# A change to a kernel

A Trainium2 kernel in raw Bass. Each change is traced through the code before it is run; then its result is given, and at the end why.

## The inputs

From the reference program:

~~~python
D_MODEL = 1024
BATCH = 1
SEQ = 512
DEPTH = 2
DEC_BATCH = 1
DEC_SEQ = 32
PAST_LEN = 512
CHUNK = 64
N_MIXERS = 2
N_GLA = (DEPTH + 1) // 2
N_DIFF = DEPTH // 2
GLA_HEADS = 4
GLA_DK = D_MODEL // 2 // GLA_HEADS
GLA_DV = D_MODEL // GLA_HEADS
GLA_RANK = 16
GLA_TAU = 16.0
GLA_IN = 2 * GLA_HEADS * GLA_DK + 2 * GLA_HEADS * GLA_DV + GLA_RANK
DIFF_HEADS = D_MODEL // 128
DIFF_HD = 64
DIFF_DV = 2 * DIFF_HD
DIFF_IN = DIFF_HEADS * (4 * DIFF_HD + DIFF_DV)
Q_BLOCK = 128
D_FF = 2816
CONV_W = 3
EPS = 1e-6
kernel_name = 'hybrid_gla_diffattn_convffn_stream_step'
~~~

The reference program's inputs, by name, type and shape:

~~~text
x_prompt: float32 [1, 512, 1024]
x_sample: float32 [1, 32, 1024]
state_gla: float32 [1, 1, 4, 128, 256]
cache_diff_k: float32 [1, 1, 512, 8, 2, 64]
cache_diff_v: float32 [1, 1, 512, 8, 128]
state_ffn_conv: float32 [2, 1, 2, 5632]
c_prompt: float32 [1, 1024]
c_sample: float32 [1, 1024]
norm_mix: float32 [2, 1024]
norm_ffn: float32 [2, 1024]
w_ada: float32 [2, 1024, 6144]
b_ada: float32 [2, 6144]
gla_w_in: float32 [1, 1024, 3088]
gla_w_alpha: float32 [1, 16, 512]
gla_b_alpha: float32 [1, 512]
gla_norm: float32 [1, 256]
gla_w_out: float32 [1, 1024, 1024]
diff_w_in: float32 [1, 1024, 3072]
diff_q_norm: float32 [1, 64]
diff_k_norm: float32 [1, 64]
diff_lambda: float32 [1, 4, 64]
diff_norm: float32 [1, 128]
diff_w_out: float32 [1, 1024, 1024]
ffn_w_in: float32 [2, 1024, 5632]
ffn_conv_w: float32 [2, 3, 5632]
ffn_conv_b: float32 [2, 5632]
ffn_w_out: float32 [2, 2816, 1024]
~~~

## The kernel

This version passes the check below. Parts that the changes do not touch are left out, as marked.

~~~python
import math
from contextlib import ExitStack
import concourse.bass as bass
from concourse import mybir
F32 = mybir.dt.float32
F32R = mybir.dt.float32r
BF16 = mybir.dt.bfloat16
U32 = mybir.dt.uint32
ALU = mybir.AluOpType
ACT = mybir.ActivationFunctionType
AX_X = mybir.AxisListType.X
P = 128
EPS = 1e-6
TAU = 16.0
CHUNK = 64
# ... lines 16 to 19 left out
T = TP + TS
# ... lines 21 to 26 left out
NCH = TP // CHUNK
# ... lines 28 to 34 left out
DH, HD = 8, 64
EV = 2 * HD
NPAIR = DH // 2
SCALE = HD ** -0.5
# ... lines 39 to 73 left out
def stream_blocks():
    out = [("qk", 0), ("v", 0), ("qk", 1), ("v", 1), ("r", 0), ("qk", 2), ("v", 2), ("r", 1), ("qk", 3), ("v", 3), ("r", 2), ("r", 3)]
    out += [("gout", b) for b in range(4)] + ffn_blocks(0)
    for p in range(NPAIR):
        out += [("dk", p), ("dq", p), ("dv", p)]
    return out + [("doutA", b) for b in range(4)] + [("doutB", 0)] + ffn_blocks(1)
BL = stream_blocks()
BN = {name: n for n, name in enumerate(BL)}
NB = len(BL)
ROW_KINDS = ("v", "dv")
ACT_KINDS = ("qk", "r", "up", "dq", "dk")
# ... lines 85 to 87 left out
PAIRS = [(("gout", 2), ("gout", 3)), (("down", 0, 3, 2), ("down", 0, 3, 3)), (("dk", 0), ("dq", 0))]
# ... lines 89 to 94 left out
for _b, _name in enumerate(BL):
    if _name[0] in ROW_KINDS:
        UNITS += [(_b, r, None) for r in range(NR)]
    elif _name[0] == "doutB":
        UNITS += [(_b, m, half) for half in range(2) for m in range(KT)]
    elif _name in PAIR_OF:
        UNITS += [(n, t, half) for half in range(2) for n in (_b, _b + 1) for t in range(2)]
    elif _name not in PAIR_OF.values():
        UNITS += [(_b, t, half) for t in range(2) for half in range(2)]
BU = [sorted((u for u in range(len(UNITS)) if UNITS[u][0] == n), key=lambda u: (UNITS[u][1], UNITS[u][2] or 0)) for n in range(NB)]
FIRST_U, LAST_U = [min(us) for us in BU], [max(us) for us in BU]
def unit_at(name, t, half):
    return BU[BN[name]][2 * t + half]
def place_units():
    bank, prev = [], []
    last, counts, small = {}, {True: 0, False: 0}, 0
    for u, (n, t, half) in enumerate(UNITS):
# ... lines 112 to 115 left out
        elif kind == "up" and BL[n][2:] == (0, 2):
            b = (4, 5, 7, 6)[u - FIRST_U[n]]
        elif BL[n] in KMAJOR:
            b = u - FIRST_U[n]
        elif kind in ("qk", "v", "r", "dq", "dk", "dv", "doutA"):
# ... lines 121 to 128 left out
    for n, name in enumerate(BL):
        if name[0] == "up" and name in PAIRED:
            us = BU[n] if name not in PAIR_OF else [BU[n][i] for i in (0, 2, 1, 3)]
        elif name in PAIR_OF:
            us = range(FIRST_U[n], FIRST_U[n] + 8)
        elif name in PAIRED:
# ... lines 135 to 142 left out
U_BANK, U_PREV, U_EVAC = place_units()
# ... lines 144 to 155 left out
PIECE_COLS = {None: slice(0, T), 0: slice(0, HALF), 1: slice(HALF, T)}
# ... lines 157 to 164 left out
pair_units = lambda name: list(range(FIRST_U[BN[name]], FIRST_U[BN[name]] + 8))
# ... lines 166 to 188 left out
def diff_fill(p):
    us = block_units(("dv", p))[2:]
    if p + 1 < NPAIR:
        us = us + block_units(("dk", p + 1)) + block_units(("dq", p + 1)) + block_units(("dv", p + 1))[:2]
# ... lines 193 to 198 left out
class Steps:
    def __init__(self, eng, sem):
        self.eng, self.sem, self.n = eng, sem, 0
    def then(self, ins):
        self.n += 1
        ins.then_inc(self.sem, 1)
        self.eng.wait_ge(self.sem, self.n)
def hybrid_stream_step(nc, A, O):
    ctx = ExitStack()
    with ctx:
        def sb(name, shape, dt=F32, c=ctx):
            return c.enter_context(nc.sbuf_tensor(name, shape, dt))
        def sem(name):
            return ctx.enter_context(nc.semaphore(name))
        ps = ctx.enter_context(nc.psum_tensor("ps", [P, 8, 512], F32))
# ... lines 214 to 236 left out
        g = ExitStack()
        oT = sb("oT", [P, KT, T], c=g)
        qk = sb("qk", [P, 2, 2, T], c=g)
        v_r = sb("v_r", [P, 2, NR, DV], c=g)
        rT = sb("rT", [P, 2, 2, T], c=g)
        qe = sb("qe", [P, 2, T], c=g)
        ke = sb("ke", [P, 2, T], c=g)
        kd = sb("kd", [P, 2, T], c=g)
        kd_r = sb("kd_r", [P, P * NPR], c=g)
        att = sb("att", [P, P * NPR], c=g)
        o_rows = sb("o_rows", [P, NR, DV], c=g)
        SB = sb("SB", [P, NCH - 1, DV], c=g)
        t1 = sb("t1", [P, T], c=g)
        bb = sb("bb", [P, T], c=g)
        S_in = sb("S_in", [P, 2, DV], c=g)
        S_out = sb("S_out", [P, 2, 2, DV], c=g)
        kd_s = sb("kd_s", [P, P], c=g)
        att_s = sb("att_s", [P, TS], c=g)
        alT = sb("alT", [HD + 2 * RANK + 1, HALF], c=g)
        w_alpha = sb("w_alpha", [HD + 2 * RANK + 1, NQ], c=g)
        aws = ExitStack()
        aw_hl = sb("aw_hl", [P, KT, 2 * RANK], F32R, c=aws)
        aws.close()
        h_smp = sb("h_smp", [P, KT, TS], c=g)
        scan0 = sb("scan0", [P, T], c=g)
        dec = sb("dec", [P, 2, NCH + 1], c=g)
        o_ss = sb("o_ss", [P, NR], c=g)
        o_rt = sb("o_rt", [P, NR], c=g)
        g.close()
        f = ExitStack()
        act_hi = sb("act_hi", [P, 2, CMAX, W], F32R, c=f)
        act_lo = sb("act_lo", [P, 2, CMAX, W], F32R, c=f)
        new_conv = sb("new_conv", [P, 2 * FT, 4], c=f)
        up = sb("up", [P, 2, W + 2], c=f)
        cv1 = sb("cv1", [P, 2, W], c=f)
        cv = sb("cv", [P, 2, 2, W], c=f)
        c_row = sb("c_row", [P, 2, DC], c=f)
        a_prod = sb("a_prod", [P, DC], c=f)
        f.close()
        d = ExitStack()
# ... lines 277 to 284 stand in the diff
        ort = sb("ort", [P, 2, 9], c=d)
        inv = sb("inv", [P, 4, 2], c=d)
        den = sb("den", [P, 2, 4], c=d)
        nmx = sb("nmx", [P, 2, 6], c=d)
        kcT = sb("kcT", [P, 2, 2, PAST], c=d)
        vc = sb("vc", [P, 2, NPAST, BC], c=d)
        kT = sb("kT", [P, 2, 2, T], c=d)
        qT = sb("qT", [P, 2, 2, T], c=d)
        sqq = sb("sqq", [P, 2, T], c=d)
        vd = sb("vd", [P, 2, NR, BC], c=d)
        aT = sb("aT", [P, 2, PAST], c=d)
        od_rows = sb("od_rows", [P, 2, NPR, BC], c=d)
        od_s = sb("od_s", [2 * TS, 2, EV], c=d)
        osq = sb("osq", [P, EV], c=d)
        vfs = sb("vfs", [2 * TS, 2, EV], c=d)
        h_smp2 = sb("h_smp2", [P, KT, TS], c=d)
        d.close()
        cpart = lambda name: cst[:, CST[name][0]:CST[name][0] + CST[name][1]]
        vpart = lambda name: vec[:, VEC[name][0]:VEC[name][0] + VEC[name][1]]
        ident, cmask, sel, bones, selm, fold, smask = (cpart(x) for x in ("ident", "cmask", "sel", "bones", "selm", "fold", "smask"))
        c_vec = vpart("c").rearrange("p (k g) -> p k g", g=2)
        norm_g = vpart("norm_g").rearrange("p (l k) -> p l k", k=KT)
        b_ada = vpart("b_ada").rearrange("p (l k) -> p l k", l=DEPTH)
        conv_c = vpart("conv").rearrange("p (a f) -> p a f", f=2 * FT)
        gla_g, d_gain, q_gain, k_gain = (vpart(x) for x in ("gla_g", "d_gain", "q_gain", "k_gain"))
        f32 = lambda ap: ap.bitcast(F32)
        pr = a_raw[:, :, 0:D].rearrange("p s (c n) -> p s c n", c=2)
        wblk = lambda t, s, kt: t[:, s, 0:kt * BC].rearrange("p (k c) -> p k c", c=BC)
        def w_parts(n):
            kt = block_kt(n)
            slot, at = hi_slot(n)
            return w_hi[:, slot, at:at + kt * BC].rearrange("p (k c) -> p k c", c=BC), wblk(w_lo, n % 3, kt)
        sq_flat = sq[:, :, :].rearrange("p a t -> p (a t)")
        c_gla = [a_part[:, :, :].rearrange("p a b -> p (a b)"), sq_flat[:, 0:D]]
        prod_gla = oT[:, KT - 2:KT, :].rearrange("p k t -> p (k t)")[:, 0:D]
        def product_at(i):
            b, c, _, _ = RIDER_AT[i]
            return b, slice(c, c + BC)
        score_bank = lambda gu: 2 + 2 * (gu % 2)
        vec_in, cst_in = sem("vec_in"), sem("cst_in")
        x_in = [sem("x_in%d" % i) for i in range(4)]
        pro_in = [sem("pro_in%d" % i) for i in range(8)]
        w_in = [sem("w_in%d" % i) for i in range(3)]
        a_in = [sem("a_in%d" % i) for i in range(2)]
        crow_in, crow_one, crow_ok, arow_ok, bias_ok = (sem(x) for x in ("crow_in", "crow_one", "crow_ok", "arow_ok", "bias_ok"))
        aw_in, gla_in, lam_loaded = sem("aw_in"), sem("gla_in"), sem("lam_loaded")
        s_in = [sem("s_in%d" % i) for i in range(2)]
        kc_in = [sem("kc_in%d" % i) for i in range(2)]
        out_done = sem("out_done")
        s_stored = [sem("s_stored%d" % i) for i in range(2)]
        k_stored = [sem("k_stored%d" % i) for i in range(2)]
        v_stored = [sem("v_stored%d" % i) for i in range(2)]
# ... lines 337 to 348 stand in the diff
        kd_turned, kd_out, att_ok, att_out = (sem(x) for x in ("kd_turned", "kd_out", "att_ok", "att_out"))
        u_ok, s_ok, o_ok, o_out, o_root, on_ok, on_turned, gated = (sem(x) for x in (
            "u_ok", "s_ok", "o_ok", "o_out", "o_root", "on_ok", "on_turned", "gated"))
        up_ok, conv_ok, silu_ok, prod_ok, act_hi_ok, act_ok = (sem(x) for x in (
            "up_ok", "conv_ok", "silu_ok", "prod_ok", "act_hi_ok", "act_ok"))
        lam_ok, lam_exp, lam_done = sem("lam_ok"), sem("lam_exp"), sem("lam_done")
        hsum_ok, hlog_ok, hinv_ok, heads_ok = (sem(x) for x in ("hsum_ok", "hlog_ok", "hinv_ok", "heads_ok"))
        sc_ok, mx_ok, p_ok, a_ok, a_turned, a_out, av_ok, av_out = (sem(x) for x in (
            "sc_ok", "mx_ok", "p_ok", "a_ok", "a_turned", "a_out", "av_ok", "av_out"))
        ort_ok, od_ok, od_turned, od_hi_ok, od_out = (sem(x) for x in ("ort_ok", "od_ok", "od_turned", "od_hi_ok", "od_out"))
        freed = lambda u: (evac_a if on_act(u) else evac_d, U_EVAC[u])
        block = ctx.enter_context(nc.Block())
        @block.sync
        def _(sp):
            def load(n):
                if n >= NB:
                    return
                if n >= 3:
                    sp.wait_ge(unit_done, LAST_U[n - 3] + 1)
                m = block_kt(n) * BC
                sp.dma_start(w_raw[:, n % 3, 0:m], A["wst"][n, :, 0:m]).then_inc(w_in[n % 3], 16)
            def ada_load(i):
                l, b = ADA_ORDER[i]
                sp.dma_start(a_pro[:, i, :, :], A["ada_w"][l, b].rearrange("p (k c) -> p k c", c=BC)).then_inc(pro_in[i], 16)
            def state_in(h):
                if h < GH:
                    if h >= 2:
                        sp.wait_ge(s_ok, 3 * (h - 2) + 3)
                    sp.dma_start(S_in[:, h % 2, :], A["state_gla"][:, h, :]).then_inc(s_in[h % 2], 16)
            def state_out(h):
                sp.wait_ge(s_ok, 3 * h + 3)
                for grp in range(2):
                    sp.dma_start(O[2 + grp][0, 0, h], S_out[:, h % 2, grp, :]).then_inc(s_stored[h % 2], 16)
            sp.dma_start(vec[:, :], A["vec"]).then_inc(vec_in, 16)
            sp.dma_start(cst[:, :], A["cst"]).then_inc(cst_in, 16)
            for i in range(4):
                sp.dma_start(xT[:, 2 * i:2 * i + 2, :], A["xT"][:, 2 * i:2 * i + 2, :]).then_inc(x_in[i], 16)
            load(0)
            sp.dma_start(aw[:, :, :], A["aw"]).then_inc(aw_in, 16)
# ... lines 388 to 394 left out
            for r in (0, HD):
# ... lines 396 to 430 left out
        def _(pool):
            pool.memset(ones[:, :], 1.0).then_inc(const_ok, 1)
            pool.memset(eps[:, :], EPS).then_inc(const_ok, 1)
# ... lines 434 to 446 left out
                        pool.wait_ge(xs_ok, XS_BASE[which])
                    else:
                        pool.wait_ge(acc_ok, acc_at(which, m, half) - 1)
                    first = sq[:, 0, c] if m == 1 else acc[:, c]
                    pool.tensor_tensor(acc[:, c], first, sq[:, m % 2, c], ALU.add).then_inc(acc_ok, 1)
            def cache_in(p):
                if p >= 2:
                    pool.wait_ge(av_ok, NU * (p - 2) + NU)
                pool.dma_start(kcT[:, p % 2], A["kcT"][:, 2 * p:2 * p + 2, :]).then_inc(kc_in[p % 2], 16)
                pool.dma_start(vc[:, p % 2], A["vc"][p]).then_inc(kc_in[p % 2], 16)
            def keys_out(p):
                pool.wait_ge(heads_ok, 6 * p + 3)
                pool.dma_start(O[4][:, 2 * p:2 * p + 2, :], kT[:, p % 2]).then_inc(k_stored[p % 2], 16)
            def values_out(p):
                pool.wait_ge(evac_d, U_EVAC[LAST_U[BN[("dv", p)]]])
                c = slice(p * BC, (p + 1) * BC)
                pool.dma_start(O[6].rearrange("(r p) e -> p r e", p=P)[:, :, c], vd[:, p % 2, 0:NPR, :]).then_inc(v_stored[p % 2], 16)
                pool.wait_ge(av_out, NU * p + NPR + 1)
                for j in range(2):
                    pool.dma_start(O[7][:, p * BC + j * EV:p * BC + (j + 1) * EV], vfs[j * TS:(j + 1) * TS, p % 2, :]).then_inc(v_stored[p % 2], 16)
            pool.wait_ge(ada_mm_ok, 8)
            row_load(0)
            pool.memset(alT[:, :], 1.0).then_inc(al_one, 1)
            pool.memset(att[:, :], 0.0).then_inc(att_zero, 1)
            pool.memset(att_s[:, :], 0.0).then_inc(att_zero, 1)
            pool.wait_ge(ada_sel_ok, 8)
            pool.wait_ge(h_ok, KT)
            for grp in range(2):
                pool.dma_start(c_gla[grp], A["c_row"][grp:grp + 1].partition_broadcast(P)).then_inc(crow_in, 16)
            for n in range(1, len(GLA_RIDERS)):
                row_load(n)
            pool.wait_ge(h_ok, 2 * KT)
            for i in range(2):
                pool.wait_ge(s_stored[i], 16 * GH)
            sum_tiles(1)
            pool.wait_ge(sums_ok, sums_at(1, 1))
            pool.dma_start(c_row[:, :, 0:D], A["c_row"].partition_broadcast(P)).then_inc(crow_in, 16)
            pool.memset(c_row[:, :, D:DC], 1.0).then_inc(crow_one, 1)
            for n in range(len(GLA_RIDERS), len(GLA_RIDERS) + len(FFN_RIDERS)):
# ... lines 486 to 496 stand in the diff
            for p in range(NPAIR):
                keys_out(p)
                if 1 <= p < NPAIR - 1:
                    cache_in(p + 1)
                values_out(p)
            pool.wait_ge(od_turned, 3 * NPAIR)
            for i in range(2):
                pool.wait_ge(v_stored[i], 24 * NPAIR)
            sum_tiles(3)
            pool.wait_ge(sums_ok, sums_at(3, 1))
            pool.dma_start(c_row[:, :, 0:D], A["c_row"].partition_broadcast(P)).then_inc(crow_in, 16)
            pool.memset(c_row[:, :, D:DC], 1.0).then_inc(crow_one, 1)
            for n in range(len(GLA_RIDERS) + len(FFN_RIDERS), len(ROW_RIDERS)):
                row_load(n)
        @block.tensor
        def _(pe):
            mm = pe.matmul
            def three(out, lhs_hi, lhs_lo, rhs_hi, rhs_lo, first, last):
                mm(out, lhs_hi, rhs_hi, start=first, stop=False)
                mm(out, lhs_hi, rhs_lo, start=False, stop=False)
                return mm(out, lhs_lo, rhs_hi, start=False, stop=last)
            def unit_terms(u, k):
                n, t, half = UNITS[u]
                kind = BL[n][0]
                hi, lo = w_parts(n)
                if kind == "doutB":
                    c, s = slice(t % 2 * P, (t % 2 + 1) * P), slice(half * HALF, (half + 1) * HALF)
                    w = 4 * k + t // 2
                    return (ps[:, U_BANK[u], 0:HALF], hi[:, w, c], lo[:, w, c], h_hi[:, KA + k, s], h_lo[:, KA + k, s])
                if kind in ROW_KINDS:
                    c0, m = RT[t]
                    return (ps[0:m, U_BANK[u], 0:BC], h_hi[:, k, c0:c0 + m], h_lo[:, k, c0:c0 + m], hi[:, k, :], lo[:, k, :])
                c = slice(t * P, (t + 1) * P)
                if kind == "down":
                    s = slice(0, HALF) if half == 0 else slice(HALF, W)
                    x_hi, x_lo = act_hi[:, BL[n][2] % 2, k, s], act_lo[:, BL[n][2] % 2, k, s]
                elif kind == "doutA":
                    s = slice(half * HALF, (half + 1) * HALF)
                    x_hi, x_lo = od_hi[:, k, s], od_lo[:, k, s]
                else:
                    s = slice(half * HALF, (half + 1) * HALF)
                    x_hi, x_lo = h_hi[:, k, s], h_lo[:, k, s]
                return (ps[:, U_BANK[u], 0:s.stop - s.start], hi[:, k, c], lo[:, k, c], x_hi, x_lo)
            def bank_free(u):
                if U_PREV[u] is not None:
                    pe.wait_ge(*freed(U_PREV[u]))
            def sample_rows(u):
                n = UNITS[u][0]
                x = h_smp if BL[n][0] == "v" else h_smp2
                pe.wait_ge(smp_ok, 1 if BL[n][0] == "v" else 2)
                for term, w in enumerate(w_parts(n)):
                    for k in range(KT):
                        j = k % 4
                        ins = mm(ps[TS * j:TS * (j + 1), U_BANK[u], 0:BC], x[:, k, :], f32(w[:, k, :]),
                                 start=(term == 0 and k < 4), stop=(term == 1 and k >= 4), skip_group_check=True)
# ... lines 552 to 584 left out
            def ada_mm(i):
# ... lines 586 to 590 left out
                for k in range(KT):
                    j = k % 4
                    ins = mm(ps[32 * j:32 * j + 32, b, c], c_st[:, k, :], src(k), start=(k < 4), stop=(k >= 4), skip_group_check=True)
                ins.then_inc(ada_mm_ok, 1)
            def ada_sel(i):
                pe.wait_ge(ada_part_ok, i + 1)
                _, _, b, c = RIDER_AT[i]
                for t in range(2):
                    ins = mm(ps[:, b, c + 2 * t:c + 2 * t + 2], a_part[:, i % 4, t * P:(t + 1) * P], sel[:, :], start=True, stop=True)
                ins.then_inc(ada_sel_ok, 1)
            def column_sums(src, first, last):
                for half in range(2):
                    ins = mm(ps[:, 4 + half, 0:HALF], ones[:, :], src[:, half * HALF:(half + 1) * HALF], start=first, stop=last)
                return ins
            def keep_warm(n, bank):
                for _ in range(n):
                    mm(ps[:, bank, 0:P], ident, ident, start=True, stop=True)
            def stats(which, half):
                c = PIECE_COLS[half]
                pe.wait_ge(acc_ok, acc_at(which, KT - 2, half))
                mm(ps[:, 4 + half, 0:HALF], ones[:, :], acc[:, c], start=True, stop=False)
                pe.wait_ge(sq_ok, sq_at(which, KT - 1, half))
                mm(ps[:, 4 + half, 0:HALF], ones[:, :], sq[:, (KT - 1) % 2, c], start=False, stop=True).then_inc(sums_ok, 1)
            def first_pair(which, name):
                us = pair_units(name)
                stage = (0, 2, 3, 4)[which]
                for half in range(2):
# ... lines 618 to 631 left out
                    elif which == 2:
# ... lines 633 to 637 left out
            def first_tile(k):
# ... lines 639 to 641 left out
                for half in range(2):
                    s = slice(half * HALF, (half + 1) * HALF)
                    mm(ps[0:2 * RANK, 4 + half, 0:HALF], aw_hl[:, k, :], h_hi[:, k, s], start=(k == 0), stop=False)
                    ins = mm(ps[0:2 * RANK, 4 + half, 0:HALF], aw_hl[:, k, :], h_lo[:, k, s], start=False, stop=(k == KT - 1))
                if k == KT - 1:
                    ins.then_inc(alow_ok, 1)
            pe.wait_ge(const_ok, 2)
            pe.wait_ge(warm_ok, 4)
            for n in WARM_COLS:
                for k in range(6):
                    mm(ps[:, 3, 0:n], h_lo[:, 0, k * 16:k * 16 + P], h_lo[:, 0, 0:n], start=True, stop=True)
# ... lines 653 to 679 left out
            def gate_logits(h):
                if h >= GH:
                    return
                if h == 0:
                    pe.wait_ge(gla_in, 48)
                    pe.wait_ge(alT_ok, 1)
                    for u in block_units(("qk", 0))[2:]:
                        pe.wait_ge(*freed(u))
                for half in range(2):
                    r = slice(half * HD, half * HD + 2 * RANK + 1)
                    ins = mm(ps[:, 2 + half, 0:HALF], w_alpha[r, h * DK:(h + 1) * DK], alT[r, :], start=True, stop=True)
                ins.then_inc(logit_ok, 1)
            def keys_and_scores(h):
# ... lines 693 to 698 left out
                for j in range(4):
                    ins = mm(ps[TS * j:TS * (j + 1), 6, 0:P], kd[:, s, TP:T], ident, start=True, stop=True)
                ins.then_inc(kd_turned, 1)
                for r in range(NPR):
                    c = slice(r * P, (r + 1) * P)
                    mm(ps[:, 3, c], ke[:, s, c], qe[:, s, c], start=True, stop=True)
                for j in range(4):
                    ins = mm(ps[TS * j:TS * (j + 1), 6, P:P + TS], ke[:, s, TP:T], qe[:, s, TP:T], start=True, stop=True)
                ins.then_inc(att_ok, 1)
            def state_terms(h, pair):
                s = h % 2
                if pair == 0:
                    pe.wait_ge(kd_out, h + 1)
                    pe.wait_ge(*freed(LAST_U[BN[("v", h)]]))
# ... lines 713 to 716 left out
                for r in (2 * pair, 2 * pair + 1):
                    for c in range(2):
                        e = slice(c * CHUNK, (c + 1) * CHUNK)
                        ins = mm(ps[:, 4 + c, (r % 2) * DV:(r % 2 + 1) * DV], kd_r[e, r * P:(r + 1) * P], v_r[e, s, r, :], start=True, stop=True)
                ins.then_inc(u_ok, 1)
            def outputs(h, r, b):
                s = h % 2
                if r < NPR:
                    mm(ps[:, b, 0:DV], att[:, r * P:(r + 1) * P], v_r[:, s, r, :], start=True, stop=False, skip_group_check=True)
                    for c in range(2):
                        n = 2 * r + c
                        if n:
                            ins = mm(ps[c * CHUNK:(c + 1) * CHUNK, b, 0:DV], qe[:, s, n * CHUNK:(n + 1) * CHUNK], SB[:, n - 1, :],
                                     start=False, stop=True, skip_group_check=True)
                else:
                    mm(ps[0:TS, b, 0:DV], att_s[:, :], v_r[:, s, NPR, :], start=True, stop=False, skip_group_check=True)
                    ins = mm(ps[0:TS, b, 0:DV], qe[:, s, TP:T], S_in[:, s, :], start=False, stop=True, skip_group_check=True)
# ... lines 734 to 741 left out
            def gla_slot(h):
                s = h % 2
                todo = iter(fill_units(h))
                def fill(step):
                    units([next(todo) for _ in range(GLA_STEPS[h][step])])
# ... lines 747 to 773 left out
                mm(ps[:, 3 if last else 4, 0:DV], kd_s[:, :], v_r[:, s, NPR, :], start=True, stop=True).then_inc(u_ok, 1)
# ... lines 775 to 790 left out
            us = pair_units(("gout", 2))
# ... lines 792 to 794 left out
            def ffn(l):
                for kind, c in FFN_ORDER:
                    if kind == "down":
                        pe.wait_ge(act_ok, l * FT + C0[c] + CH[c])
                    for b in range(CH[c] if kind == "up" else D // BC):
# ... lines 800 to 802 left out
                        elif name in PAIR_OF:
                            us = pair_units(name)
                            units(us[0:5])
                            stats(2, 0)
                            units(us[5:8])
                        elif name not in PAIRED:
                            units(block_units(name))
            ffn(0)
            def head_sums(p, idx):
                if p >= NPAIR:
                    return
                n, which, piece = 6 * p + idx, idx // 3, idx % 3
                src = (sq, sqq)[which]
                us = block_units((("dk", "dq")[which], p))
                pe.wait_ge(*freed(us[1 if piece == 0 else 3]))
                if p == 0 and idx < 5:
                    if idx >= 2:
                        pe.wait_ge(hlog_ok, idx - 1)
                else:
                    pe.wait_ge(hlog_ok, n)
                if idx == 0:
                    if p >= 2:
                        pe.wait_ge(od_out, 3 * (p - 1))
                rhs = src[:, piece, 0:TP] if piece < 2 else src[:, :, TP:T]
                mm(ps[:, head_bank(p, idx), 0:TP if piece < 2 else 2 * TS], bones, rhs, start=True, stop=True).then_inc(hsum_ok, 1)
            def turn_heads(p, part, bank):
                if part == 0:
                    pe.wait_ge(od_ok, p + 1)
                    pe.wait_ge(hlog_ok, min(6 * p + 12, 6 * NPAIR))
                elif bank == 7:
                    pe.wait_ge(od_out, 3 * p + part)
                if part < 2:
                    for r in range(NPR):
                        ins = pe.transpose(ps[:, bank, r * P:(r + 1) * P], od_rows[:, p % 2, r, part * EV:(part + 1) * EV], ident)
                else:
                    ins = pe.transpose(ps[:, bank, 0:2 * TS], od_s[:, p % 2, :], ident[0:2 * TS, 0:2 * TS])
                ins.then_inc(od_turned, 1)
            def scores(gu):
                p, i = divmod(gu, NU)
                if p >= NPAIR:
                    return
                j, r = UNIT_ORDER[i]
                s = p % 2
# ... lines 846 to 853 stand in the diff
                    for jj in range(2):
                        for c in range(2):
                            e = slice(c * HD, (c + 1) * HD)
                            q = 32 * (2 * jj + c)
                            mm(ps[q:q + TS, b, :], qT[e, s, jj, TP:T], kcT[e, s, jj, :], start=True, stop=True)
                    for jj in range(2):
                        for c in range(2):
                            e = slice(c * HD, (c + 1) * HD)
                            q = 32 * (2 * jj + c)
                            ins = mm(ps[q:q + TS, b + 1, 0:TS], qT[e, s, jj, TP:T], kT[e, s, jj, TP:T], start=True, stop=True)
# ... lines 864 to 875 stand in the diff
                j, r = UNIT_ORDER[i]
                s = gu % 2
                pe.wait_ge(a_ok, gu + 1)
                if gu:
                    pe.wait_ge(av_out, gu)
                if j is None:
                    keys = pr[:, s].rearrange("p c n -> p (c n)")
                    for b in range(NPAST):
                        mm(ps[:, 6, b * 2 * TS:(b + 1) * 2 * TS], keys[:, b * P:(b + 1) * P], selw[:, p % 2, :], start=True, stop=True)
                    for q in range(4):
                        ins = mm(ps[TS * q:TS * (q + 1), 6, NPAST * 2 * TS:(NPAST + 1) * 2 * TS], keys[:, PAST:PAST + TS], selw[:, p % 2, :],
                                 start=True, stop=True)
                else:
                    for b in range(r + 1):
                        ins = pe.transpose(ps[:, 6, b * P:(b + 1) * P], pr[:, s, 0, b * P:(b + 1) * P], ident)
                ins.then_inc(a_turned, 1)
            def values(gu):
                p, i = divmod(gu, NU)
                j, r = UNIT_ORDER[i]
                s = p % 2
                pe.wait_ge(a_out, gu + 1)
                if j in (None, 0):
                    pe.wait_ge(*freed(block_units(("dv", p))[r]))
                if j is None:
                    for b in range(NPAST + 1):
                        for jj in range(2):
                            e = slice(jj * EV, (jj + 1) * EV)
                            v = vc[:, s, b, e] if b < NPAST else vd[:, s, NPR, e]
                            ins = mm(ps[jj * TS:(jj + 1) * TS, 6, 0:EV], aT[:, gu % 2, b * 2 * TS + jj * TS:b * 2 * TS + (jj + 1) * TS], v,
                                     start=(b == 0), stop=(b == NPAST), skip_group_check=True)
                    for jj in range(2):
                        ins = mm(ps[jj * TS:(jj + 1) * TS, 6, EV:2 * EV], fold, vd[:, s, NPR, jj * EV:(jj + 1) * EV], start=True, stop=True,
                                 skip_group_check=True)
                else:
                    for b in range(r + 1):
                        ins = mm(ps[:, 6, 0:EV], aT[:, gu % 2, b * P:(b + 1) * P], vd[:, s, b, j * EV:(j + 1) * EV], start=(b == 0), stop=(b == r))
                ins.then_inc(av_ok, 1)
            first_pair(2, ("dk", 0))
            dv0 = block_units(("dv", 0))
# ... lines 915 to 952 left out
        def _(act):
            step = Steps(act, act_step)
# ... lines 955 to 964 left out
            def square(which, m, half=None):
                c = PIECE_COLS[half]
                if which:
                    act.wait_ge(evac_d, U_EVAC[square_unit(which, m, 1 if half is None else half)])
# ... lines 969 to 983 left out
            def root(which):
                act.wait_ge(sums_ok, which + 1)
                hv = acc[:, :].rearrange("p (a t) -> p a t", a=2)
                step.then(A_(hv, ps[:, 4:6, 0:HALF], ACT.Ln, bias=eps[:, :], scale=1.0 / D))
                A_(acc[:, :], acc[:, :], ACT.Exp, scale=-0.5).then_inc(rstd_ok, 1)
            def half_root(which, half):
                act.wait_ge(sums_ok, sums_at(which, half))
                c = PIECE_COLS[half]
                step.then(A_(acc[:, c], ps[:, 4 + half, 0:HALF], ACT.Ln, bias=eps[:, :], scale=1.0 / D))
                A_(acc[:, c], acc[:, c], ACT.Exp, scale=-0.5).then_inc(rstd_ok, 1)
            def half_modulated(which, half, ks):
                l, sub = which // 2, which % 2
                for k in ks:
                    act.wait_ge(xs_ok, XS_BASE[which] + KT * half + k + 1)
                    for grp, c in ((0, slice(0, HALF)),) if half == 0 else ((0, slice(HALF, TP)), (1, slice(TP, T))):
# ... lines 999 to 1006 left out
            def modulated(which, k):
                l, sub = which // 2, which % 2
                act.wait_ge(xs_ok, KT * which + k + 1)
                for grp, c in ((0, slice(0, TP)), (1, slice(TP, T))):
# ... lines 1011 to 1014 left out
            def evacuate(u, then_split=True):
# ... lines 1016 to 1023 left out
                s = slice((half or 0) * HALF, ((half or 0) + 1) * HALF)
                if kind == "qk":
                    A_(qk[:, BL[n][1] % 2, t, s], ps[:, b, 0:HALF], ACT.Identity, scale=DK ** -0.5 if t == 0 else 1.0).then_inc(evac_a, 1)
                elif kind == "r":
# ... lines 1028 to 1030 left out
                elif kind in ("dk", "dq"):
                    p = BL[n][1]
                    squares, dst, gain_ = (sq, kT, k_gain) if kind == "dk" else (sqq, qT, st[:, 0:1])
                    if t == 0 and half == 0 and p:
                        act.wait_ge(heads_ok, 6 * p - (3 if kind == "dk" else 0))
                        if p >= 2:
                            act.wait_ge(sc_ok, NU * (p - 1))
                            if kind == "dk":
# ... lines 1039 to 1049 left out
            act.wait_ge(const_ok, 2)
# ... lines 1051 to 1072 left out
            def gates(h):
# ... lines 1074 to 1077 left out
                step.then(A_(hv(t1[:, :]), ps[:, 2:4, 0:HALF], ACT.Abs))
                step.then(A_(t1[:, :], t1[:, :], ACT.Exp, scale=-1.0))
                A_(t1[:, :], t1[:, :], ACT.Ln, bias=1.0).then_inc(lsp_ok, 1)
            def decays(h):
# ... lines 1082 to 1087 left out
                A_(dec[:, s, 0:NCH], bb[:, 0:TP].rearrange("p (c t) -> p c t", t=CHUNK)[:, :, CHUNK - 1], ACT.Exp, scale=1.0 / TAU)
# ... lines 1089 to 1101 left out
            def gla_slot(h):
# ... lines 1103 to 1141 left out
                step.then(A_(o_ss[0:TS, NPR:NR], o_ss[0:TS, NPR:NR], ACT.Ln, bias=eps[0:TS, :], scale=1.0 / DV))
# ... lines 1143 to 1147 left out
            act.copy(alT[HD:HD + 2 * RANK, :], ps[0:2 * RANK, 5, 0:HALF]).then_inc(alT_ok, 1)
# ... lines 1149 to 1208 left out
            def ffn(l):
# ... lines 1210 to 1214 left out
                for kind, c in FFN_ORDER:
# ... lines 1216 to 1224 left out
                    for b in range(CH[c]):
                        n = BN[(kind, l, c, b)]
                        j = b % 2
                        for t in range(2):
# ... lines 1229 to 1233 left out
                            elif t == 0:
# ... lines 1235 to 1257 left out
            def head_norms(p, idx):
# ... lines 1259 to 1266 left out
                A_(x, y, ACT.Ln, bias=eps[:, :], scale=1.0 / HD).then_inc(hlog_ok, 1)
                act.wait_ge(hlog_ok, n + 1)
                A_(x, x, ACT.Exp, scale=-0.5).then_inc(hinv_ok, 1)
            def exps(gu):
# ... lines 1271 to 1278 left out
                if j is None:
# ... lines 1280 to 1283 left out
                else:
                    nk = (r + 1) * P
                    for c in range(2):
                        ins = A_(pr[:, s, c, 0:nk], ps[:, b + c, 0:nk], ACT.Exp, bias=nmx[:, s, c:c + 1], accum_out=den[:, s, c:c + 1])
                    ins.then_inc(p_ok, 1)
            def values_out(gu):
# ... lines 1290 to 1297 left out
                if j is None:
# ... lines 1299 to 1307 left out
            def output_roots(p):
# ... lines 1309 to 1311 left out
                step.then(A_(oss[0:2 * TS, o, 8:9], oss[0:2 * TS, o, 8:9], ACT.Ln, bias=eps[0:2 * TS, :], scale=1.0 / EV))
# ... lines 1313 to 1325 left out
            us, dv0 = pair_units(("dk", 0)), block_units(("dv", 0))
# ... lines 1327 to 1383 left out
        def _(dve):
            step = Steps(dve, dve_step)
# ... lines 1386 to 1395 left out
            def ada_add(i):
                l, b = ADA_ORDER[i]
                dve.wait_ge(ada_sel_ok, i + 1)
                t = slice(2 * b, 2 * b + 2)
# ... lines 1400 to 1425 left out
            def gla_biases():
                dve.wait_ge(arow_ok, GLA_ROWS_DONE)
                t = slice(2 * GLA_RIDERS[0], 2 * GLA_RIDERS[-1] + 2)
                TT(ada[:, 0, t, :], ada[:, 0, t, :], b_ada[:, 0, t, None].broadcast_to([P, 2 * len(GLA_RIDERS), 2]), ALU.add).then_inc(bias_ok, 1)
                dve.wait_ge(bias_ok, 1)
            def make_gain(which, ks, n_ada):
# ... lines 1432 to 1439 left out
                step.then(STT(out=gain[:, k0:k1, :], in0=ada[:, l, first + k0:first + k1, :], scalar=1.0,
                              in1=norm_g[:, 2 * sub + l, k0:k1, None].broadcast_to([P, k1 - k0, 2]), op0=ALU.add, op1=ALU.mult))
            def scaled(which, k, rms):
                if k >= 2:
                    dve.wait_ge(h_ok, NORM_H[which] + k - 1)
                for grp, c in ((0, slice(0, TP)), (1, slice(TP, T))):
                    ins = STT(out=sq[:, k % 2, c], in0=xT[:, k, c], scalar=gain[:, k, grp:grp + 1], in1=rms[grp], op0=ALU.mult, op1=ALU.mult)
                ins.then_inc(xs_ok, 1)
            def modulated_lo(which, k):
                l, sub = which // 2, which % 2
                dve.wait_ge(h_hi_ok, NORM_H[which] + k + 1)
                for grp, c in ((0, slice(0, TP)), (1, slice(TP, T))):
# ... lines 1452 to 1454 left out
            def half_scaled(which, half, k):
                if k >= 2:
                    dve.wait_ge(h_ok, NORM_H[which] + KT * half + k - 1)
                for grp, c in ((0, slice(0, HALF)),) if half == 0 else ((0, slice(HALF, TP)), (1, slice(TP, T))):
                    ins = STT(out=sq[:, k % 2, c], in0=xT[:, k, c], scalar=gain[:, k, grp:grp + 1], in1=acc[:, c], op0=ALU.mult, op1=ALU.mult)
                ins.then_inc(xs_ok, 1)
            def half_tiles(which, half, ks):
                l, sub = which // 2, which % 2
                for k in ks:
# ... lines 1464 to 1469 left out
                    for grp, c in ((0, slice(0, HALF)),) if half == 0 else ((0, slice(HALF, TP)), (1, slice(TP, T))):
# ... lines 1471 to 1473 left out
            def stage_end(which, name, gate_row, junk_cols, before, n_ada):
                def out(u):
                    n, t, half = UNITS[u]
                    b = BL[n][-1]
                    stream_unit(u, 2 * b + t, half, gate_row, junk_cols, None if before is None else unit_at(before + (b,), t, half))
                n = BN[name + (2,)]
                us = pair_units(name + (2,))
# ... lines 1481 to 1528 left out
            def stream_unit(u, m, half, gate_row, junk_cols, u_before):
                l = gate_row // 6
                if u_before is not None:
# ... lines 1532 to 1539 left out
            def stream_out(name, gate_row, junk_cols, before, rows=False):
                for u in block_units(name):
# ... lines 1542 to 1546 left out
                    elif before is not None:
# ... lines 1548 to 1552 left out
            dve.wait_ge(const_ok, 2)
            for b in range(4):
                dve.tensor_copy(h_lo[:, 0, b * P:(b + 1) * P], ones[:, :]).then_inc(warm_ok, 1)
# ... lines 1556 to 1579 left out
            TT(h_smp[:, :, :], f32(h_hi[:, :, TP:T]), f32(h_lo[:, :, TP:T]), ALU.add).then_inc(smp_ok, 1)
            def gates(h):
# ... lines 1582 to 1588 left out
                step.then(dve.tensor_tensor_scan(bb[:, :], scan0[:, :], bb[:, :], 0.0, ALU.mult, ALU.add))
                ch = lambda ap: ap[:, 0:TP].rearrange("p (c t) -> p c t", t=CHUNK)
                TT(ch(t1), ch(bb), ch(bb)[:, :, CHUNK - 1:CHUNK].broadcast_to([P, NCH, CHUNK]), ALU.subtract)
# ... lines 1592 to 1612 left out
            def states(h, pair):
# ... lines 1614 to 1617 left out
                for c in range(4 * pair, 4 * pair + 4):
                    u = ps[:, 4 + c % 2, (c // 2 % 2) * DV:(c // 2 % 2 + 1) * DV]
                    dst = SB[:, c, :] if c < NCH - 1 else S_out[:, s, 0, :]
                    if c == 0:
                        step.then(dve.tensor_copy(dst, u))
# ... lines 1623 to 1627 left out
                    else:
                        step.then(ins)
# ... lines 1630 to 1704 left out
            def ffn(l):
# ... lines 1706 to 1714 left out
                for kind, c in FFN_ORDER:
# ... lines 1716 to 1724 left out
                    for b in range(CH[c]):
                        n = BN[(kind, l, c, b)]
                        j = b % 2
                        for t in range(2):
# ... lines 1729 to 1732 left out
                            step.then(STT(out=cv1[:, t, :], in0=x[:, 1:W + 1], scalar=w(1), in1=cv1[:, t, :], op0=ALU.mult, op1=ALU.add))
                            STT(out=cv[:, j, t, :], in0=x[:, 2:W + 2], scalar=w(2), in1=cv1[:, t, :], op0=ALU.mult, op1=ALU.add).then_inc(conv_ok, 1)
                            tile += 1
                            if t == (0 if BL[n] in PAIR_OF else 1):
                                low(n + 2)
                            rows((2 if t == 0 and ub // 2 in LONG_PAIRS[l] else 1) if j == 0 and ub else int(j == 1 and t == 0))
                            if j:
                                gates_done += 1
                                dve.wait_ge(silu_ok, gates_done)
                                TT(cv[:, 0, t, :], cv[:, 1, t, :], cv[:, 0, t, :], ALU.mult).then_inc(prod_ok, 1)
                                rows(1)
                                dve.wait_ge(act_hi_ok, gates_done)
                                m = 2 * (b // 2) + t
                                TT(act_lo[:, c % 2, m, :], cv[:, 0, t, :], f32(act_hi[:, c % 2, m, :]), ALU.subtract).then_inc(act_ok, 1)
                        ub += 1
            ffn(0)
            dve.wait_ge(nc_stored, 16)
            dve.wait_ge(lam_loaded, 16)
            dve.wait_ge(h_ok, H_BASE[4])
            TT(h_smp2[:, :, :], f32(h_hi[:, :, TP:T]), f32(h_lo[:, :, TP:T]), ALU.add).then_inc(smp_ok, 1)
            lp = lam_in[:, :, :].rearrange("p (a b) d -> p a b d", b=2)
            step.then(TT(lp[:, :, 0, :], lp[:, :, 0, :], lp[:, :, 1, :], ALU.mult))
            dve.tensor_reduce(st[:, 2:4], lp[:, :, 0, :], AX_X, ALU.add).then_inc(lam_ok, 1)
            dve.tensor_scalar(st[:, 0:1], q_gain, SCALE, None, ALU.mult)
            dve.tensor_scalar(st[:, 1:2], d_gain, 1.0 - LAM_INIT, None, ALU.mult)
            dve.wait_ge(lam_exp, 1)
            step.then(TT(st[:, 6:7], st[:, 5:6], st[:, 4:5], ALU.subtract))
            step.then(dve.tensor_scalar(st[:, 7:8], st[:, 6:7], -LAM_INIT, None, ALU.add))
            STT(out=st[:, 8:9], in0=cpart("isc1"), scalar=st[:, 7:8], in1=cpart("isc0"), op0=ALU.mult, op1=ALU.add).then_inc(lam_done, 1)
            def heads_normalised(p, idx):
                if p >= NPAIR:
                    return
                n, which, piece = 6 * p + idx, idx // 3, idx % 3
                dve.wait_ge(hinv_ok, n + 1)
                x, y = (kT, qT)[which][:, p % 2], (sq, sqq)[which]
                if piece < 2:
                    TT(x[:, piece, 0:TP], x[:, piece, 0:TP], y[:, piece, 0:TP], ALU.mult).then_inc(heads_ok, 1)
                else:
                    TT(x[:, :, TP:T], x[:, :, TP:T], y[:, :, TP:T], ALU.mult).then_inc(heads_ok, 1)
            def maxima(gu):
                p, i = divmod(gu, NU)
                if p >= NPAIR:
                    return
                j, r = UNIT_ORDER[i]
                s, b = gu % 2, score_bank(gu)
                dve.wait_ge(sc_ok, gu + 1)
                if gu >= 2:
                    dve.wait_ge(p_ok, gu - 1)
                if j is None:
                    dve.tensor_reduce(nmx[:, s, 0:1], ps[:, b, :], AX_X, ALU.max, negate=True)
                    step.then(dve.tensor_reduce(nmx[:, s, 1:2], ps[:, b + 1, 0:TS], AX_X, ALU.max, negate=True))
# ... lines 1784 to 1789 stand in the diff
                if p >= NPAIR:
                    return
                j, r = UNIT_ORDER[i]
                s = gu % 2
                dve.wait_ge(p_ok, gu + 1)
                if j is None:
                    step.then(TT(den[:, s, 2:3], den[:, s, 0:1], den[:, s, 1:2], ALU.add))
                    step.then(dve.reciprocal(den[:, s, 3:4], den[:, s, 2:3]))
                    step.then(TT(den[:, s, 2:3], den[:, s, 3:4], st[:, 8:9], ALU.mult))
                    dve.tensor_scalar(selw[:, p % 2, :], selm, den[:, s, 2:3], None, ALU.mult).then_inc(a_ok, 1)
                else:
                    nk = (r + 1) * P
                    if gu >= 4:
                        dve.wait_ge(av_out, gu - 3)
                    step.then(dve.reciprocal(inv[:, gu % 4, :], den[:, s, 0:2]))
                    step.then(STT(out=den[:, s, 2:3], in0=inv[:, gu % 4, 1:2], scalar=den[:, s, 0:1], in1=st[:, 7:8], op0=ALU.mult, op1=ALU.mult))
                    STT(out=pr[:, s, 0, 0:nk], in0=pr[:, s, 1, 0:nk], scalar=den[:, s, 2:3], in1=pr[:, s, 0, 0:nk],
                        op0=ALU.mult, op1=ALU.add).then_inc(a_ok, 1)
            def weights_out(gu):
                p, i = divmod(gu, NU)
                j, r = UNIT_ORDER[i]
                dve.wait_ge(a_turned, gu + 1)
                if gu >= 2:
                    dve.wait_ge(av_ok, gu - 1)
                if j is None:
                    n = (NPAST + 1) * 2 * TS
                    dve.tensor_copy(aT[:, gu % 2, 0:n], ps[:, 6, 0:n]).then_inc(a_out, 1)
                else:
                    dve.tensor_copy(aT[:, gu % 2, 0:(r + 1) * P], ps[:, 6, 0:(r + 1) * P]).then_inc(a_out, 1)
            def heads_low(p, part_, bank):
                dve.wait_ge(od_hi_ok, 3 * p + part_ + 1)
                hi, lo, k = (od_hi, od_lo, 2 * p) if p < NPAIR - 1 else (h_hi, h_lo, KA)
                if part_ < 2:
                    STT(out=lo[:, k + part_, 0:TP], in0=ps[:, bank, :], scalar=st[:, 1:2], in1=f32(hi[:, k + part_, 0:TP]),
                        op0=ALU.mult, op1=ALU.subtract).then_inc(od_out, 1)
                else:
                    STT(out=lo[:, k:k + 2, TP:T], in0=ps[:, bank, 0:2 * TS].rearrange("p (j t) -> p j t", j=2), scalar=st[:, 1:2],
                        in1=f32(hi[:, k:k + 2, TP:T]), op0=ALU.mult, op1=ALU.subtract).then_inc(od_out, 1)
            def outputs_normalised(p):
# ... lines 1829 to 1833 left out
            us, dv0 = pair_units(("dk", 0)), block_units(("dv", 0))
# ... lines 1835 to 1848 left out
            for p in range(NPAIR):
                last = p == NPAIR - 1
                todo = diff_fill(p)
                for i in range(NU):
# ... lines 1853 to 1865 left out
                    if owed is not None:
# ... lines 1867 to 1897 left out
def _layout(inputs):
# ... lines 1899 to 1908 left out
    for n, name in enumerate(BL):
# ... lines 1910 to 1912 left out
        elif kind == "v":
            w = gw[:, 2 * NQ + i * DV:2 * NQ + (i + 1) * DV]
        elif kind == "r":
            w = gw[:, 2 * NQ + NV + i * DV:2 * NQ + NV + (i + 1) * DV]
        elif kind == "gout":
            w = go[:, i * BC:(i + 1) * BC]
        elif kind == "doutA":
            w = do[0:KA * P, i * BC:(i + 1) * BC]
        elif kind == "doutB":
            w = np.concatenate([do[(KA + k) * P:(KA + k + 1) * P, b * BC:(b + 1) * BC] for k in range(KT - KA) for b in range(4)], axis=0)
        elif kind in ("dq", "dk", "dv"):
            c0 = ("dq", "dk", "dv").index(kind) * D + i * BC
            w = dw[:, c0:c0 + BC]
        elif kind == "up":
# ... lines 1927 to 1940 left out
    for n, i in enumerate(FFN_RIDERS + LAST_RIDERS):
        l, b = ADA_ORDER[i]
        for t in range(2):
            e = slice(b * BC + t * P, b * BC + (t + 1) * P)
# ... lines 1945 to 1969 left out
    part("cmask")[:] = (row[:, None] <= row[None, :]) & (row[:, None] // CHUNK == row[None, :] // CHUNK)
    for q in range(2):
        part("sel")[q::32, q] = 1.0
        part("bones")[q * HD:(q + 1) * HD, q * HD:(q + 1) * HD] = 1.0
# ... lines 1974 to 1979 left out
    scan0[:, 0:TP:CHUNK] = 0.0
# ... lines 1981 to 1987 left out
def kernel(**inputs):
# ... lines 1989 to 2005 left out
    k = out[4].transpose(2, 1, 0).reshape(T, DH, 2, HD)
# ... lines 2007 to 2010 left out
~~~

## The check

Each version is built for the chip and then run in the instruction-level simulator with its race detector on. The run must end, and the outputs must be finite and agree with the reference within bounds. A version can fail by a data race, a semaphore race, a deadlock, NaN or inf, wrong values, a read of memory that it has not written, or a refusal by the build. The simulator fills memory that was never written with NaN and refuses most reads of bytes that still belong to an earlier tile.

## Change 1, to the kernel above

~~~diff
--- before.py
+++ after.py
@@ -277,8 +277,6 @@
         od_hi = sb("od_hi", [P, KA, T], F32R, c=d)
         od_lo = sb("od_lo", [P, KA, T], F32R, c=d)
         st = sb("st", [P, 96], c=d)
-        low_rows = sb("low_rows", [P, P], BF16, c=d)
-        neg_cols = sb("neg_cols", [P, P], BF16, c=d)
         selw = sb("selw", [P, 2, 2 * TS], c=d)
         lam_in = sb("lam_in", [P, 4, HD], c=d)
         oss = sb("oss", [P, 2, 9], c=d)
@@ -337,12 +335,12 @@
         nc_stored = sem("nc_stored")
         w_hi_ok, w_lo_ok = sem("w_hi_ok"), sem("w_lo_ok")
         unit_done, evac_a, evac_d = sem("unit_done"), sem("evac_a"), sem("evac_d")
-        const_ok, mask_ok, smp_ok, warm_ok = sem("const_ok"), sem("mask_ok"), sem("smp_ok"), sem("warm_ok")
+        const_ok, smp_ok, warm_ok = sem("const_ok"), sem("smp_ok"), sem("warm_ok")
         c_zero, c_ok = sem("c_zero"), sem("c_ok")
         ada_mm_ok, ada_part_ok, ada_sel_ok, ada_ok = sem("ada_mm_ok"), sem("ada_part_ok"), sem("ada_sel_ok"), sem("ada_ok")
         sq_ok, acc_ok, sums_ok, rstd_ok = sem("sq_ok"), sem("acc_ok"), sem("sums_ok"), sem("rstd_ok")
         xs_ok, h_hi_ok, h_ok = sem("xs_ok"), sem("h_hi_ok"), sem("h_ok")
-        dve_step, act_step, pool_step = sem("dve_step"), sem("act_step"), sem("pool_step")
+        dve_step, act_step = sem("dve_step"), sem("act_step")
         aw_hi_ok, aw_ok, alow_ok, al_one, alT_ok, att_zero = (sem(x) for x in ("aw_hi_ok", "aw_ok", "alow_ok", "al_one", "alT_ok", "att_zero"))
         logit_ok, lsp_ok, logit_out, b_ok, exp_ok, qkd_ok = (sem(x) for x in (
             "logit_ok", "lsp_ok", "logit_out", "b_ok", "exp_ok", "qkd_ok"))
@@ -486,11 +484,6 @@
                 row_load(n)
             sum_tiles(2)
             pool.wait_ge(unit_done, LAST_U[BN[("down", 0, 3, 3)]] + 1)
-            pool.memset(low_rows[:, :], 0.0).then_inc(pool_step, 1)
-            pool.memset(neg_cols[:, :], 0.0).then_inc(pool_step, 1)
-            pool.wait_ge(pool_step, 2)
-            pool.memset(low_rows[:, 0:CHUNK], 1.0).then_inc(mask_ok, 1)
-            pool.memset(neg_cols[:, CHUNK:P], -1e30).then_inc(mask_ok, 1)
             pool.wait_ge(nc_stored, 16)
             cache_in(0)
             cache_in(1)
@@ -846,8 +839,6 @@
                 b = score_bank(gu)
                 if gu >= 2:
                     pe.wait_ge(p_ok, gu - 1)
-                if gu == 0:
-                    pe.wait_ge(mask_ok, 2)
                 pe.wait_ge(heads_ok, 6 * p + 3 + (3 if j is None else j + 1))
                 if j is None:
                     pe.wait_ge(kc_in[s], 32 * (p // 2 + 1))
@@ -864,12 +855,8 @@
                 else:
                     nk = (r + 1) * P
                     for c in range(2):
-                        mm(ps[:, b + c, nk - P:nk], low_rows[c * HD:c * HD + 1, :], neg_cols[c * HD:c * HD + 1, :], start=True, stop=False,
-                           skip_group_check=True)
-                    for c in range(2):
                         e = slice(c * HD, (c + 1) * HD)
-                        ins = mm(ps[:, b + c, 0:nk], qT[e, s, j, r * P:(r + 1) * P], kT[e, s, j, 0:nk], start=False, stop=True,
-                                 skip_group_check=True)
+                        ins = mm(ps[:, b + c, 0:nk], qT[e, s, j, r * P:(r + 1) * P], kT[e, s, j, 0:nk], start=True, stop=True)
                 ins.then_inc(sc_ok, 1)
             def turn_weights(gu):
                 p, i = divmod(gu, NU)
@@ -1784,6 +1771,7 @@
                     TT(nmx[:, s, 2:3], nmx[:, s, 0:1], nmx[:, s, 1:2], ALU.min).then_inc(mx_ok, 1)
                 else:
                     nk = (r + 1) * P
+                    step.then(dve.memset(ps[0:CHUNK, b:b + 2, nk - CHUNK:nk], -1e30))
                     dve.tensor_reduce(nmx[:, s, 0:2], ps[:, b:b + 2, 0:nk], AX_X, ALU.max, negate=True).then_inc(mx_ok, 1)
             def combined(gu):
                 p, i = divmod(gu, NU)
~~~

### Trace

1. Hunks in order.
 - SBUF scope `d` loses `low_rows` and `neg_cols`, [128,128] BF16, 256 B per partition each. Everything allocated from `selw` onward moves down.
 - Semaphores `mask_ok` and `pool_step` are gone.
 - Pool loses four memsets and its `pool_step` wait, between the `unit_done` wait and the `nc_stored` wait.
 - PE `scores` loses the `mask_ok` wait at gu 0.
 - PE `scores` loses the K=1 mask matmuls. The score matmul becomes `start=True, stop=True` in banks b and b+1.
 - DVE `maxima` gains `step.then(dve.memset(ps[0:CHUNK, b:b+2, nk - CHUNK:nk], -1e30))`.

2. Layout. Is 512 B less in scope `d` harmful, given that `g`, `f` and `d` overlay each other? With TS=32 (four blocks of TS rows fill 128 partitions) T is 544. If KA is 6, `od_hi` and `od_lo` take 26112 B together and `st` 384 B, so `selw` starts at 26496 from the scope base instead of 27008. `lam_in` follows at 27008, the small buffers to about 28288, `kcT` to 36480, `vc` to 44672, `kT` to 53376, `qT` to 62080, `sqq` to 66432, `vd` to 76672 and `aT` to 80768.

3. Scope `f` under them, if CMAX is 6 and W is 546: `act_hi` to 26208, `act_lo` to 52416, `new_conv` to 53120, `up` to 57504, `cv1` to 61872, `cv` to 70608, then `c_row`. CMAX, W and KA are defined in lines left out, so these are estimates. On them `selw`, `lam_in` and `kcT` lie over `act_lo` both before and after. `kT` still spans `act_lo`, `new_conv` and the head of `up`; `qT` still begins in `up`; `sqq` still lies in `cv`; `vd` still spans `cv` and `c_row`. No buffer gains a new partner in scope `f` on these figures.

4. Are those overlays guarded? `cache_in(0)` still comes after `pool.wait_ge(unit_done, LAST_U[BN[("down", 0, 3, 3)]] + 1)` and `pool.wait_ge(nc_stored, 16)`, both kept. DVE waits on `nc_stored` and `lam_loaded` before its diff work. For the return to `f`, Pool loads `c_row` only after `od_turned` reaches 3*NPAIR and both `v_stored` reach 24*NPAIR. The load of `lam_in` is in lines left out; by the estimate it moves from straddling `act_lo` tiles 0 and 1 of slot 0 to tile 0 alone, so a wait that served the old place should serve the new one. A small residual doubt stays here.

5. Removed names. The printed uses of `mask_ok` are the two memset increments and the PE wait, all removed. `pool_step` had two increments and the absolute wait for 2, also removed. An absolute 2 leaves no room for earlier increments. Unseen lines could name it later, but no printed line does. `low_rows` and `neg_cols` were read only in `scores`. No wait is left without an increment, so no deadlock arises from this part.

6. Did the `mask_ok` wait order something else for PE at gu 0? It carried Pool's completion of `sum_tiles(2)` and the last layer-0 `down` unit. PE issues that unit itself. The operands `qT` and `kT` come through `pe.wait_ge(heads_ok, 6 * p + 3 + (3 if j is None else j + 1))`, and cache operands through `kc_in[s]`. Banks 2 and 3 are not Pool's, because Pool cannot reach PSUM. Nothing that `scores` touches depended on the dropped wait.

7. Mask semantics. The old product set `low_rows` to 1 in columns 0..63, which become output partitions 0..63, and `neg_cols` to -1e30 in columns 64..127 of the last 128 keys. So rows 0..63 by columns nk-64..nk-1 received -1e30. The new memset covers partitions 0..63, both banks, and the same columns. For r=0, nk=128: columns 64..127. For r=1, nk=256: 192..255. For r=3, nk=512: 448..511, the end of the bank. All other elements got zero before and now get nothing. In fp32, score plus -1e30 rounds to -1e30, so the replacement gives the same value.

8. Accumulation flags. Each of banks b and b+1 receives one score matmul of contraction 64. The Trainium skill's page "PSUM — Partial Sum Buffer" says `first_mm` clears the bits over the bank and overwrites, so stale contents of the previous use vanish from the columns that the matmul writes. The `j is None` branch does not change and takes no memset. There its valid sample columns must stay unmasked, and the memset sits in the `else` branch only.

9. Could the memset meet the matmul in flight? `ins` is the c=1 matmul and carries `sc_ok`; the c=0 matmul precedes it, and the skill's TensorE page states that matmuls complete in program order. DVE runs `dve.wait_ge(sc_ok, gu + 1)` before the memset. At gu 0 and banks 2,3 it needs sc_ok 1; at gu 1 and banks 4,5 it needs 2; at gu 2 it is back on banks 2,3. There PE has waited `p_ok` ≥ 1 and DVE itself `p_ok` ≥ 1, so the exponentials of gu 0 have left the banks. While DVE edits one pair of banks, PE scores of the next unit go to the other pair.

10. DVE memset followed by DVE reduce over the same bytes: a same-engine read after write is not safe by order alone, since the skill's VectorE page reports stale reads even with the DRAIN. `Steps.then` attaches `then_inc(dve_step, 1)` and then `wait_ge(self.sem, self.n)`, with n raised first, so the reduce starts after the memset has completed. The extra count is local to `step`; printed waits on `dve_step` all come through that object.

11. ACT reading the scores: `exps(gu)` uses `bias=nmx[:, s, c:c + 1]`, which only the reduce produces, and the reduce raises `mx_ok`. Its wait line is left out, but it must cover `nmx`. The reduce completes after the memset, so `mx_ok` implies that the mask landed. The later PE overwrite for gu+2 waits on `p_ok`, closing the write-after-write chain memset, `mx_ok`, exponentials, `p_ok`, PE.

12. Legality and values. The memset output is fp32 in PSUM, a 4-byte dtype that VectorE may write, starting at partition 0, with a pattern of 2 banks by 64 elements. Bank b+1 is at most 5. The reduce negates a maximum over columns that include at least 64 unmasked ones: row 0 at r=0 sees keys 0..63. So `nmx` is finite and Exp(-1e30 + nmx) is 0. `den` stays positive, and `reciprocal` produces no inf. The transposed `pr` holds zeros there, as before.

13. Pool's timing changes only by the loss of four memsets. `cache_in` may run earlier, but its two preceding waits are unchanged.

14. Weighing: no certain fault appears. The riskiest new access is the DVE memset into the score banks, closed before by `dve.wait_ge(sc_ok, gu + 1)` and after by the wait inside `step.then` with `mx_ok`. What remains is the shifted overlay in `d`, whose exact sizes and some guards are unseen, and a possible unseen use of a removed semaphore. The forecast is that the version passes.

Verdict before the run: it passes the check (chance of passing: 90 in 100).

### Result

The version passed the check. It also gave the right result on a Trainium2 chip.

## Why change 1 passed

A near version failed with a data race:

~~~text
PsumBankConflict: PSUM bank conflict (core 0): DVE WRITE(ps) and the earlier PE WRITE(ps) both use PSUM bank 2, partitions 0-31, and nothing orders them: the earlier instruction is PE instruction #5381 and engine DVE is only synchronized with PE instructions through #5380.
Prior Instruction I-6467 :  PE Matmult wait:S[heads_ok]>=4 out=[dt.float32@ps_set+1024:[[4096, 128], [1, 64]]] in=[dt.float32@kT_set:[[2176, 64], [1, 64]], dt.float32@qT_set:[[2176, 64], [1, 128]]] start_tensor_calc=True stop_tensor_calc=True tile_size=(64, 128) tile_position=(0, 0) 
[cut]
~~~

From that version to this one:

~~~diff
--- before.py
+++ after.py
@@ -857,10 +857,5 @@
                     for c in range(2):
                         e = slice(c * HD, (c + 1) * HD)
-                        mm(ps[:, b + c, 0:nk - CHUNK], qT[e, s, j, r * P:(r + 1) * P], kT[e, s, j, 0:nk - CHUNK], start=True, stop=True,
-                           skip_group_check=True)
-                    for c in range(2):
-                        e = slice(c * HD, (c + 1) * HD)
-                        ins = mm(ps[CHUNK:P, b + c, nk - CHUNK:nk], qT[e, s, j, r * P + CHUNK:(r + 1) * P], kT[e, s, j, nk - CHUNK:nk],
-                                 start=True, stop=True, skip_group_check=True)
+                        ins = mm(ps[:, b + c, 0:nk], qT[e, s, j, r * P:(r + 1) * P], kT[e, s, j, 0:nk], start=True, stop=True)
                 ins.then_inc(sc_ok, 1)
             def turn_weights(gu):
@@ -1768,12 +1763,7 @@
                 j, r = UNIT_ORDER[i]
                 s, b = gu % 2, score_bank(gu)
+                dve.wait_ge(sc_ok, gu + 1)
                 if gu >= 2:
                     dve.wait_ge(p_ok, gu - 1)
-                elif gu == 0:
-                    dve.wait_ge(*freed(pair_units(("dk", 0))[7]))
-                if j is not None:
-                    nk = (r + 1) * P
-                    step.then(dve.memset(ps[0:CHUNK, b:b + 2, nk - CHUNK:nk], -1e30))
-                dve.wait_ge(sc_ok, gu + 1)
                 if j is None:
                     dve.tensor_reduce(nmx[:, s, 0:1], ps[:, b, :], AX_X, ALU.max, negate=True)
@@ -1781,4 +1771,6 @@
                     TT(nmx[:, s, 2:3], nmx[:, s, 0:1], nmx[:, s, 1:2], ALU.min).then_inc(mx_ok, 1)
                 else:
+                    nk = (r + 1) * P
+                    step.then(dve.memset(ps[0:CHUNK, b:b + 2, nk - CHUNK:nk], -1e30))
                     dve.tensor_reduce(nmx[:, s, 0:2], ps[:, b:b + 2, 0:nk], AX_X, ALU.max, negate=True).then_inc(mx_ok, 1)
             def combined(gu):
~~~

The easiest break is DVE writing -1e30 into a score bank while PE still writes it. In this version `dve.wait_ge(sc_ok, gu + 1)` stands before the memset, and `ins.then_inc(sc_ok, 1)` sits on the last score matmul. TensorE matmuls complete in program order (skill, TensorE page), so both banks are finished.

The near version placed the memset ahead of that wait and relied on disjoint regions. The message names PE I-6467, which writes bank 2, 64 columns from offset 1024, on 128 partitions, after `heads_ok` ≥ 4. That fits `ps[:, b + c, 0:nk - CHUNK]` with nk=128, c=0, j=0, p=0. The DVE write is not named by id; it is likely the memset on partitions 0-63, columns 64..127. The bytes differ, but the bank and quadrant are the same. The deciding rule is in the message ("both use PSUM bank 2, partitions 0-31, and nothing orders them") and in the skill's PSUM page, which guards by bank × quadrant rather than by address.

After the memset, `step.then` waits for its completion before the reduce. The reduce raises `mx_ok`, and PE reuses the pair only after `pe.wait_ge(p_ok, gu - 1)`. The full-width matmul now writes the masked corner too, so the memset must also follow it for the values to be right.

The trace in hindsight. Step 9 decided it, with step 10 for the reduce. Step 7 has two false statements. "All other elements got zero before": the mask matmul covered only `nk - P:nk`; at r=1 columns 0..127 got no mask write, and the score matmul overwrote them on clear bits. "the replacement gives the same value": `neg_cols` was BF16, so its -1e30 was rounded, while the memset writes fp32; the exponentials are zero either way. Steps 2 and 3 assumed KA, CMAX and W, step 4 leaned on the unseen `lam_in` load, and step 11 on the unseen wait in `exps`. The pass settles the doubts about removed semaphores and shifted overlays for the simulator; the chip run also gave the right result.

To carry over. When a mask moves from PE into a DVE write on the same PSUM score bank, check that the DVE write waits on the last matmul into that bank × quadrant, even if the columns are disjoint, and that the following reduce waits for the DVE write.
